# A change to a kernel

A Trainium2 kernel in Tile for eight cores. Each change is traced through the code before it is run; then its result is given, and at the end why.

## The inputs

From the reference program:

~~~python
D_MODEL = 1024
BATCH = 1
SEQ = 256
DEPTH = 2
N_META = 16
EPS = 1e-6
MASK_VALUE = -1e30
SWA_HEADS = 8
SWA_KV_HEADS = 2
SWA_HEAD_DIM = 64
SWA_WINDOW = 128
SWA_BLOCK = 128
MLA_HEADS = 8
MLA_Q_LORA = 384
MLA_KV_LORA = 256
MLA_NOPE_DIM = 64
MLA_ROPE_DIM = 32
MLA_V_DIM = 64
MLA_QUERY_BLOCK = 128
ROPE_THETA = 10000.0
ATTN_ALIGN = 128
ATTN_SPLITS = (SWA_HEADS * SWA_HEAD_DIM, SWA_KV_HEADS * SWA_HEAD_DIM, SWA_KV_HEADS * SWA_HEAD_DIM,
               MLA_Q_LORA, MLA_KV_LORA, MLA_ROPE_DIM)
ATTN_IN = sum(ATTN_SPLITS)
ATTN_MIX = SWA_HEADS * SWA_HEAD_DIM + MLA_HEADS * MLA_V_DIM
GLA_HEADS = 4
GLA_KEY_DIM = D_MODEL // 2
GLA_VALUE_DIM = D_MODEL
GLA_HEAD_K = GLA_KEY_DIM // GLA_HEADS
GLA_HEAD_V = GLA_VALUE_DIM // GLA_HEADS
GLA_GATE_RANK = 16
GLA_GATE_TAU = 16.0
GLA_CHUNK = 64
GLA_SPLITS = (GLA_KEY_DIM, GLA_KEY_DIM, GLA_VALUE_DIM, GLA_VALUE_DIM, GLA_GATE_RANK)
GLA_IN = sum(GLA_SPLITS)
PEER_N_KEYS = 128
PEER_EXPERTS = PEER_N_KEYS ** 2
~~~

The reference program's inputs, by name, type and shape, before any split over the cores:

~~~text
x: bfloat16 [1, 256, 1024]
meta_tokens: bfloat16 [16, 1024]
attn_norm: bfloat16 [1, 1024]
attn_w_in: bfloat16 [1, 1024, 1440]
mla_q_norm: bfloat16 [1, 384]
mla_w_uq: bfloat16 [1, 384, 768]
mla_kv_norm: bfloat16 [1, 256]
mla_w_ukv: bfloat16 [1, 256, 1024]
swa_sinks: bfloat16 [1, 8]
attn_w_out: bfloat16 [1, 1024, 1024]
gla_norm: bfloat16 [1, 1024]
gla_w_in: bfloat16 [1, 1024, 3088]
gla_w_gate: bfloat16 [1, 16, 512]
gla_b_gate: bfloat16 [1, 512]
gla_out_norm: bfloat16 [1, 256]
gla_w_out: bfloat16 [1, 1024, 1024]
ffn_norm: bfloat16 [2, 1024]
peer_w_query: bfloat16 [2, 1024, 1024]
peer_sub_keys: bfloat16 [2, 2, 128, 64]
peer_u: bfloat16 [2, 16384, 1024]
peer_v: bfloat16 [2, 16384, 1024]
final_norm: bfloat16 [1024]
~~~

## The kernel

This version passes the check below. Parts that the changes do not touch are left out, as marked.

~~~python
import ml_dtypes
import numpy as np
# ... lines 3 to 9 stand in the diff
G = [list(range(8))]
EPS = 1e-6
NEG = -1e30
_ALL = ("core_a", "core_b", "hbm")
def input_shard_spec():
    return {
# ... lines 16 to 24 left out
def _tables():
    pos = np.arange(272, dtype=np.float32)
    inv = (np.float32(10000.0) ** (-np.arange(0, 32, 2, dtype=np.float32) / np.float32(32))).astype(np.float32)
    ang = (pos[None, :] * inv[:, None]).astype(np.float32)
    c, s = np.cos(ang).astype(np.float32), np.sin(ang).astype(np.float32)
    cs = np.concatenate([c, c, -s, s], 0).astype(np.float32)
# ... lines 31 to 33 left out
    b = np.zeros((128, 1578), np.float32)
# ... lines 35 to 51 left out
def kernel(tc, ins, outs, dbg=None):
    nc = tc.nc
    V, S, P, GP = nc.vector, nc.scalar, nc.tensor, nc.gpsimd
# ... lines 55 to 58 left out
        if dbg is not None and name in dbg:
            GP.dma_start(out=dbg[name][tuple(slice(0, n) for n in ap.shape)], in_=ap)
    ET = mybir.EngineType
    with (tc.sbuf_pool(name="sb", bufs=1) as sb, tc.psum_pool(name="ps", bufs=1) as psp,
# ... lines 63 to 65 left out
        def enter(name):
            leave()
            cm = tc.tile_pool(name=name, bufs=1, reuse_waits="tile")
# ... lines 69 to 74 left out
        PERS = {"tb", "gst0", "gst", "gv0", "gv", "identf", "iot", "ones", "onef", "epst", "wi", "wg_b", "wgf", "hT0", "h1", "h3",
                "p0h2", "p1h2", "p0xa", "glxa", "p1xa", "ue"}
        def t(shape, dt, name, tag=None, bufs=None):
            kw = {"tag": tag or name}
            if bufs:
                kw["bufs"] = bufs
            pool = sb if name in PERS or name.startswith(("un", "skr", "skT", "wq", "uT", "vt", "wout")) else cur[0]
            return pool.tile(shape, dt, name=name, **kw)
        def ps(shape, name, tag="mm", bufs=3, dt=F32):
            return psp.tile(shape, dt, name=name, tag=tag, bufs=bufs)
# ... lines 85 to 88 left out
        xt0 = t([128, 1024], BF, "xt0")
# ... lines 90 to 93 left out
        v2 = lambda ap: ap.rearrange("(a b) -> a b", b=128)
        win = ins["attn_w_in"][0].rearrange("(a p) c -> p a c", p=128)
        w3 = t([128, 8, 768], BF, "wout_a", tag="wout")[:]
        xT = t([128, 8, 272], BF, "xT")
        w12 = t([128, 8, 192], BF, "w12")
        S.dma_start(out=tb[:, 0:402], in_=tb_d[:, 0:402])
# ... lines 100 to 109 stand in the diff
        nc.sync.dma_start(out=w12[:, :, 128:192], in_=win[:, :, bass.ds(pid // 4 * 64 + 640, 64)])
        gst = t([47, 128], BF, "gst")
        row = 0
        def grow(ap, n):
            nonlocal row
            GP.dma_start(out=gst[row:row + n, :], in_=ap)
            row += n
            return row - n
        g_qn = grow(v2(ins["mla_q_norm"][0]), 3)
# ... lines 119 to 124 stand in the diff
        g_bg = grow(v2(ins["gla_b_gate"][0]), 1)
        NG = row
        cso = t([64, 34], F32, "cso")
        nc.sync.dma_start(out=cso[:, 0:32], in_=cs_d[:, bass.ds(pid * 32 + 16, 32)])
        nc.sync.dma_start(out=cso[:, 32:34], in_=cs_d[:, bass.ds(pid * 2, 2)])
        sk_raw = [t([128, 2, 64], BF, f"skr{l}") for l in range(2)]
        nc.sync.dma_start(out=tb[:, 402:], in_=tb_d[:, 402:])
        uq = t([128, 3, 128], BF, "uq")
        nc.sync.dma_start(out=uq[:, :, 0:96], in_=ins["mla_w_uq"][0].rearrange("(a p) c -> p a c", p=128))
        ukv = t([128, 2, 128], BF, "ukv")
        nc.sync.dma_start(out=ukv[:], in_=ins["mla_w_ukv"][0].rearrange("(a p) c -> p a c", p=128))
# ... lines 136 to 138 left out
        nc.sync.dma_start(out=sink[:], in_=ins["swa_sinks"][0:1, 0:1].to_broadcast([128, 1]))
        idb = tb[:, 0:128]
        ones = t([128, 128], BF, "ones")
        V.memset(ones[:], 1.0)
        onef = t([128, 128], F32, "onef")
        V.memset(onef[:], 1.0)
        epst = t([128, 1], F32, "epst")
        V.memset(epst[:], EPS)
        identf = t([128, 128], F32, "identf")
        V.tensor_copy(identf[:], idb)
        iot = t([128, 128, 16], BF, "iot")
        V.memset(w3[:, :, 704:768], 0.0)
        def after(x, y):
            tc.add_manual_dep(x.ins, y.ins.name, mybir.DependencyInfo(mybir.DependencyClass.Sync, mybir.DependencyReason.DATA), reason="load pacing")
# ... lines 153 to 161 left out
        def load_rows(L, dst, src, step, i0=0, i1=None):
# ... lines 163 to 173 left out
        class Flip:
# ... lines 175 to 186 left out
            def turn(self):
                if self.i == 16:
                    return
                i = self.i
                self.i += 1
                src = self.ue[:, i] if i < self.ne else self.un[i]
                pp = self.pp[i] = ps([128, 8, 128], f"up{self.l}_{i}", tag="tr", bufs=2, dt=BF)
                for d in range(8):
                    P.transpose(pp[:, d, :], src[:, d * 128:(d + 1) * 128], idb)
            def take(self, eng="H"):
                if self.k == self.i:
                    return
                i = self.k
                self.k += 1
                pp = self.pp.pop(i)
                if eng == "H":
                    eng = "VA"[i % 2]
                if eng == "A":
                    S.copy(self.uT[:, i], pp[:])
                else:
                    V.tensor_copy(self.uT[:, i], pp[:])
            def step(self, n=1, eng="H"):
                for _ in range(n):
                    self.turn()
                    self.take(eng)
        def drain(g):
            for _ in g:
                pass
        bc = lambda ap, n: ap.unsqueeze(2).to_broadcast([128, ap.shape[1], n])
        r8 = lambda ap: ap.rearrange("p (r t) -> p r t", r=8)
        KT = ((0, 16), (16, 128), (144, 128))
# ... lines 218 to 221 left out
        def fill(n):
            for _ in range(n):
                P.matmul(warm[:, 0:384], ones[:], tb[:, 0:384], start=True, stop=True)
# ... lines 225 to 244 left out
        lsend = t([128, 7, 2, 34], BF, "lsend")
        GP.memset(lsend[:, 5], 0.0)
        vp = t([128, 2, 3, 128], F32, "vp")
        GP.memset(vp[:], 0.0)
        def flip_x(j):
            c0, n = KT[j]
            pp = ps([128, 8, 128], f"xp{j}", tag="tr", bufs=2, dt=BF)
            for d in range(8):
                P.transpose(pp[:, d, 0:n], XS[j][:, d * 128:(d + 1) * 128], idb[0:n, 0:n])
            return xT[:, :, c0:c0 + n], pp[:, :, 0:n]
        lp = ps([128, 6, 34], "lp", tag="acc", bufs=2)
        for d0 in (0, 4):
            V.tensor_copy(w3[:, d0:d0 + 4, 672:688], w3[:, d0:d0 + 4, 656:672])
            V.tensor_copy(w3[:, d0:d0 + 4, 688:704], w3[:, d0:d0 + 4, 640:656])
            for i in (0, 1, 2, 3, 4, 5):
                for part in (xoh, xol):
                    if i == 0 and d0 == 0 and part is xol:
                        fill(3)
                    for d in range(d0, d0 + 4):
                        P.matmul(lp[:, i, :], w3[:, d, i * 128:(i + 1) * 128], part[:, d, :],
                                 start=d == 0 and i == 0 and part is xoh, stop=d == 7 and i == 5 and part is xol, skip_group_check=True)
            if d0 == 0:
                mop = ps([128, 34], "mop")
                P.matmul(mop[:], onef[:], sdo[:], start=True, stop=True)
                fill(1)
                mo = t([128, 34], F32, "mo")
                V.tensor_scalar(mo[:], mop[:], 1.0 / 1024, EPS, ALU.mult, ALU.add)
                eo = t([128, 34], F32, "eo")
                V.tensor_scalar(eo[:], mo[:], EPS, None, ALU.mult)
                lmo = t([128, 34], F32, "lmo")
# ... lines 275 to 281 stand in the diff
        S.activation(lsq[:], lp[:, 0:5, :], ACT.Square)
        wh = t([128, 8, 192], BF, "wh")
        wl = t([128, 8, 192], BF, "wl")
        def whi(d):
            S.activation(wh[:, d, :], w12[:, d, :], ACT.Copy, scale=gv0[:, d:d + 1])
        def wlo(d):
            return V.scalar_tensor_tensor(wl[:, d, :], w12[:, d, :], gv0[:, d:d + 1], wh[:, d, :], ALU.mult, ALU.subtract)
        for d in range(3):
            whi(d)
        gv = t([128, 48], F32, "gv")
        V.tensor_copy(gv[:, 0:NG], gvp[:, 0:NG])
        ka_ = t([64, 34], F32, "kra")
        V.tensor_tensor(ka_[:], lp[0:64, 5, :], rxo[0:64, :], ALU.mult)
        lsd = t([128, 2, 34], F32, "lsd")
        V.tensor_reduce(lsd[:, 0, :], lsq[:, 0:3].rearrange("p d t -> p t d"), AX.X, ALU.add)
        V.tensor_tensor(lsd[:, 1, :], lsq[:, 3, :], lsq[:, 4, :], ALU.add)
        kb_ = t([64, 34], F32, "krb")
        V.tensor_tensor(kb_[:], ka_[:], cso[:], ALU.mult)
        lg = t([128, 5, 34], F32, "lg")
        V.tensor_tensor(lg[:], lp[:, 0:5, :], bc(gv[:, g_qn:g_qn + 5], 34), ALU.mult)
        x1 = flip_x(1)
        x2 = flip_x(2)
        lsp = ps([128, 2, 34], "lsp")
        P.matmul(lsp[:], onef[:], lsd[:], start=True, stop=True)
        kc_ = t([32, 34], F32, "krc")
        V.tensor_tensor(kc_[:], kb_[0:32, :], kb_[32:64, :], ALU.add)
# ... lines 308 to 312 left out
        S.activation(lln[:], lf[:], ACT.Ln)
        lr = t([128, 2, 34], F32, "lr")
        S.activation(lr[:], lln[:], ACT.Exp, scale=-0.5)
        V.tensor_copy(lsend[0:32, 5, 0, :], kc_[:])
        V.tensor_copy(x1[0][:, 4:8], x1[1][:, 4:8])
        x0 = flip_x(0)
        fill(10)
        V.tensor_copy(x2[0], x2[1])
        V.tensor_tensor(lsend[0:32, 5, 1, :], kc_[:], lsend[0:32, 5, 0, :], ALU.subtract)
        lx = t([128, 5, 34], F32, "lx")
        V.tensor_tensor(lx[:, 0:3], lg[:, 0:3], lr[:, 0:1, :].to_broadcast([128, 3, 34]), ALU.mult)
        V.tensor_tensor(lx[:, 3:5], lg[:, 3:5], lr[:, 1:2, :].to_broadcast([128, 2, 34]), ALU.mult)
        V.tensor_copy(lsend[:, 0:5, 0, :], lx[:])
        V.tensor_tensor(lsend[:, 0:5, 1, :], lx[:], lsend[:, 0:5, 0, :], ALU.subtract)
        lrx = t([128, 8, 7, 2, 34], BF, "lrx")
        tile_mesh_allgather_device(tc, lrx[:].rearrange("p r a b t -> p r (a b t)"), lsend[:].rearrange("p a b t -> p (a b t)"),
                                   "R p f -> S p R f", replica_groups=G)
        GP.iota(iot[:], pattern=[[1, 128], [0, 16]], base=0, channel_multiplier=0, allow_small_or_imprecise_dtypes=True)
        V.tensor_copy(*x0)
        fl0 = Flip(0)
        L0 = Loads(None, 2)
        fl0.load(L0, 0, 4)
        for d in range(3, 8):
            whi(d)
        p1 = ps([128, 272], "p1")
        for d in range(8):
            wi_ = wlo(d)
            if d == 0:
# ... lines 341 to 347 stand in the diff
        fl0.load(L0, 4, 10)
        for l in range(2):
            L0.go(sk_raw[l][:], ins["peer_sub_keys"][l].rearrange("a n k -> n a k"))
        for b in range(2):
            for c in (0, 4):
                L0.go(wout[b * 64:b * 64 + 64, c:c + 4], wsrc[b, :, c:c + 4, :])
        wq0 = t([128, 8, 1024], BF, "wq0", tag="wq")
        for c in range(0, 8, 2):
            L0.go(wq0[:, c:c + 2], ins["peer_w_query"][0][c * 128:(c + 2) * 128, :].rearrange("(a p) c -> p a c", p=128))
        fl0.load(L0, 10, 16)
        wi = t([128, 8, 528], BF, "wi")
        wg_b = t([16, 128], BF, "wg_b")
        gwin = ins["gla_w_in"][0].rearrange("(a p) c -> p a c", p=128)
        L0.go(wi[:, :, 512:528], gwin[:, :, 3072:3088])
        L0.go(wg_b[:], ins["gla_w_gate"][0])
        L0.go(wi[:, :, 0:128], gwin[:, :, bass.ds(pid // 2 * 128, 128)])
        L0.go(wi[:, :, 128:256], gwin[:, :, bass.ds(pid // 2 * 128 + 512, 128)])
        V.tensor_copy(uq[:, :, 96:112], uq[:, :, 80:96])
        V.tensor_copy(uq[:, :, 112:128], uq[:, :, 64:80])
        def window_values(j):
            c0, n = KT[j]
            pv = ps([128, 64], f"pv{j}", tag="tr", bufs=2)
            for d in range(8):
                P.matmul(pv[:], xT[:, d, c0:c0 + 128], wh[:, d, 128:192], start=d == 0, stop=False)
                P.matmul(pv[:], xT[:, d, c0:c0 + 128], wl[:, d, 128:192], start=False, stop=d == 7)
            (V.tensor_copy if j else S.copy)(vp[0:n, 0, j, 0:64], pv[0:n, :])
        fill(2)
# ... lines 375 to 379 left out
        class Head:
# ... lines 381 to 386 left out
            def scores(self, qi):
# ... lines 388 to 390 left out
                sp = self.sp[qi] = ps([128, 272], f"s{qi}{self.a}")
# ... lines 392 to 397 left out
            def exps(self, qi):
                a, sp, mxv = self.a, self.sp[qi], self.mxv[qi]
# ... lines 400 to 430 left out
                tp = ps([128, 3, 128], f"pt{qi}{a}", tag="tr", bufs=2)
# ... lines 432 to 443 left out
                    self.osp = ps([128, 272], f"osp{self.a}", tag="acc", bufs=2)
# ... lines 445 to 448 left out
            def out(self):
                hs = slice(self.a * 64, self.a * 64 + 64)
# ... lines 451 to 456 left out
        def up(w, i0, n, name):
            pp = ps([128, 272], name, tag="acc", bufs=2)
# ... lines 459 to 478 left out
        V.tensor_tensor(kaT[:], p1[64:128, :], rx[64:128, :], ALU.mult)
        S.copy(kbT[0:64, :], pk[0:64, :])
        S.activation(qbT[0:64, :], pq[0:64, :], ACT.Copy, scale=96 ** -0.5)
        hd0 = Head(0, qaT, kaT)
        hd1 = Head(1, qbT, kbT)
        fill(2)
        hd0.scores(1)
        hd0.scores(2)
        V.scalar_tensor_tensor(qr[64:128, :], pq[64:128, :], 96 ** -0.5, cs[64:128, :], ALU.mult, ALU.mult)
        hd0.most(1)
        V.tensor_tensor(qbT[64:96, :], qr[64:96, :], qr[96:128, :], ALU.add)
# ... lines 490 to 492 left out
        S.copy(vT[64:128, :], pk[64:128, :])
        fill(2)
# ... lines 495 to 501 left out
        hd1.scores(2)
        hd1.exps(1)
        f1 = hd0.flip(1)
        fill(1)
        hd1.most(2)
# ... lines 507 to 513 stand in the diff
        hd0.weights(0)
        hd1.exps(0)
        f0 = hd0.flip(0)
        window_values(1)
# ... lines 518 to 524 stand in the diff
            S.copy(vp[0:n, 1, j, 64:128], pv[0:n, :])
        g1 = hd1.flip(1)
        hd0.values(1, *f1)
        g2 = hd1.flip(2)
        hd0.values(2, *f2)
# ... lines 530 to 536 stand in the diff
        hd1.values(0, *g0)
        hd1.out()
        fill(2)
        orx = t([128, 8, 2, 34], BF, "orx")
        tile_mesh_alltoall_device(tc, orx[:].rearrange("p r a t -> p r (a t)"), osend[:].rearrange("p r a t -> p r (a t)"), replica_groups=G)
        skT = []
        for l in range(2):
            pp = ps([128, 128], f"skp{l}", dt=BF)
            P.transpose(pp[:], sk_raw[l][:].rearrange("p a k -> p (a k)"), idb)
            st = t([128, 256], F32, f"skT{l}")
            GP.memset(st[:], 0.0)
            S.copy(st[0:64, 0:128], pp[0:64, :])
            S.copy(st[64:128, 128:256], pp[64:128, :])
            skT.append(st)
        fl0.step(3, "H")
        fill(1)
        fl0.step(1, "H")
        h1 = t([128, 8, 34], F32, "h1")
        for dh in range(2):
            hp = ps([128, 4, 2, 34], f"h1p{dh}", tag="acc", bufs=2)
# ... lines 557 to 560 left out
            V.tensor_tensor(ht[:], hT[:, dh * 4:dh * 4 + 4], hp[:, :, 0, :], ALU.add)
            V.tensor_tensor(h1[:, dh * 4:dh * 4 + 4], ht[:], hp[:, :, 1, :], ALU.add)
        fl0.turn()
        fl0.turn()
        D("h1", h1[:])
        def norm(h, g0, name, nt, low=None, t0=0, tag=None):
            def tt(shape, dt, name_):
                return t(shape, dt, name_, tag=tag and tag + name_[len(name):])
            sq = tt([128, 8, nt], F32, name + "sq")
            S.activation(sq[:], h[:, :, t0:t0 + nt], ACT.Square)
            hg = tt([128, 8, nt], F32, name + "hg")
            V.tensor_tensor(hg[:], h[:, :, t0:t0 + nt], bc(gv[:, g0:g0 + 8], nt), ALU.mult)
            sd = tt([128, nt], F32, name + "sd")
            V.tensor_reduce(sd[:], sq[:].rearrange("p d t -> p t d"), AX.X, ALU.add)
            qh = ql = None
            if low is not None:
                qh = tt([128, 8, nt], BF, name + "qh")
                S.copy(qh[:], hg[:])
                if low:
                    ql = tt([128, 8, nt], BF, name + "ql")
                    V.tensor_tensor(ql[:], hg[:], qh[:], ALU.subtract)
            sp = ps([128, nt], name + "sp")
            P.matmul(sp[:], onef[:], sd[:], start=True, stop=True)
            ln = tt([128, nt], F32, name + "ln")
            S.activation(ln[:], sp[:], ACT.Ln, bias=epst[:], scale=1.0 / 1024)
            r = tt([128, nt], F32, name + "r")
            S.activation(r[:], ln[:], ACT.Exp, scale=-0.5)
# ... lines 588 to 596 stand in the diff
                self.gi = gi
                self.l, self.k, self.q, self.t0, self.n, self.R, self.mcol, self.scol = l, f"p{l}g{gi}", q, t0, n, R, mcol, scol
            def tk(self, shape, dt, name, bufs=2):
                return t(shape, dt, self.k + name, tag="tk" + name, bufs=bufs)
            def first(self, s):
                R = self.R
                vals, ix, rep = self.tk([128, 2, 16], F32, "v"), self.tk([128, 3, 16], U32, "ix"), self.tk([128, 256], F32, "rep")
# ... lines 604 to 606 left out
                for step in range(5):
                    for p in range(2):
                        sp, rp, lo, hi = sps[p], rps[p], vals[0:R, p, 0:8], vals[0:R, p, 8:16]
                        if step == 0:
                            V.max(lo, sp)
                        elif step == 1:
                            V.match_replace(rp, lo, sp, -3e38)
                        elif step == 2:
                            V.max(hi, rp)
                        elif step == 3:
                            V.max_index(ix[0:R, p, 0:8], lo, sp)
                        else:
                            V.max_index(ix[0:R, p, 8:16], hi, rp)
                        yield
                self.idr = self.tk([128, 2, 16, 16], BF, "idr")
                S.copy(self.idr[0:R], ix[0:R, 0:2, :].unsqueeze(3).to_broadcast([R, 2, 16, 16]))
            def second(self):
# ... lines 624 to 645 left out
                eq, em, X = self.tk([128, 2, 16, 16], BF, "eq", 1), self.tk([128, 2, 16, 16], BF, "em", 1), self.tk([128, 2, 16], BF, "X")
# ... lines 647 to 699 left out
                    wp = ps([128, 4, 128], f"{self.k}wp{c}", tag="tr", bufs=2)
# ... lines 701 to 718 left out
            def down(self, vt, d0, d1, w0=0, w1=None):
                w1 = w1 or self.w
                for d in range(d0, d1, 2):
                    yp = ps([128, 2, w1 - w0], f"{self.k}yp{w0}_{d}", tag="acc", bufs=2)
# ... lines 723 to 738 left out
            def total(self, h, h2):
                n, t0 = self.w // 8, self.t0
                sp = ps([128, 8, n], self.k + "sum")
                for rr in range(8):
                    P.matmul(sp[:], idb, self.yr[:, rr], start=rr == 0, stop=rr == 7)
                return V.tensor_tensor(h2[:, :, t0:t0 + n], h[:, :, t0:t0 + n], sp[:], ALU.add)
        def peer(l, h, nt, wq, fl, g0, late, after_v, fin=None):
            nm = f"p{l}"
            qh, ql, r, hi = norm(h, g0, nm + "n", nt, low=l == 0)
            xa = gather(hi, nm, nt)
            while fl.k < fl.i:
                fl.take()
            S.preload_act_table_set("gelu_apprx_tanh_and_others")
            parts = [qh, ql] if l == 0 else [qh]
            M0 = nt == 34
            ld = []
            vt = Tiles(f"v{l}", ins["peer_v"][l])
            qp = ps([128, 8, nt], nm + "qp", tag="acc", bufs=2)
            for hh in range(8):
                k = 0
                for d in range(8):
                    for part in parts:
                        mm = P.matmul(qp[:, hh, :], wq[:, d, hh * 128:(hh + 1) * 128], part[:, d, :], start=k == 0, stop=k == 8 * len(parts) - 1)
                        k += 1
                if M0 and hh == 3:
                    ld.append(Loads(mm))
                    vt.load(ld[0], 0, fl.i // 2 * 2)
            groups = [(0, 16, 128, 146, 128), (16, 16, 128, 146, 128)]
            if nt == 34:
                groups.append((32, 2, 16, 274, 144))
            rt = []
            for gi, (t0, n, R, mcol, scol) in enumerate(groups):
                q = t([128, 8, n], F32, f"{nm}q{gi}")
                V.tensor_tensor(q[:], qp[:, :, t0:t0 + n], r[:, t0:t0 + n].unsqueeze(1).to_broadcast([128, 8, n]), ALU.mult)
# ... lines 773 to 778 stand in the diff
            ga = t([128, 16, 8, nt], BF, nm + "ga")
            clock = [0.0, 1.0]
            vn = [2 * len(vt.buf)]
            def acts():
                for i in range(16):
                    ap_ = ps([128, 8, nt], f"{nm}ac{i}")
                    for d in range(8):
                        mm = P.matmul(ap_[:], fl.uT[:, i, d, :], xa[:, :, d, :], start=d == 0, stop=d == 7)
                    S.activation(ga[:, i], ap_[:], ACT.Gelu_apprx_tanh)
                    more = fl.i < 16
                    fl.step(1, "A")
                    clock[1] += 0.5 * more
                    if not ld:
                        ld.append(Loads(mm))
                    L = ld[0]
                    nv = fl.i // 2 * 2
                    if nv > vn[0]:
                        vt.load(L, vn[0], nv)
                        vn[0] = nv
                    yield
# ... lines 799 to 805 stand in the diff
                for _ in main:
                    clock[0] += cost
                    for g in list(live):
                        if next(g, live) is live:
                            live.remove(g)
                        else:
                            clock[0] += cost
                    while clock[1] <= clock[0]:
                        if next(act, None) is None:
                            pass
                        clock[1] += 1.11
                for g in live:
                    run(g)
            run(A.first(sab[:, 0, :]))
            run(A.second(), B.first(sab[:, 1, :]))
            if M:
                run(M.first(sm_), cost=0.02)
            run(A.spread(), cost=1.45 if M else 1.3)
            am = A.matrix()
            for _ in range(2):
                next(am)
                next(am)
                next(act, None)
# ... lines 829 to 835 stand in the diff
            bs = B.spread()
            next(bs)
            drain(act)
            A.weigh(ga, 8)
            drain(bs)
            av = A.down(vt, 0, 8)
            bm = B.matrix()
            for _ in range(3):
                next(av)
            next(bm)
            next(bm)
            next(av)
            drain(bm)
            h2 = t([128, 8, nt], F32, nm + "h2")
            if M:
                drain(M.second())
                next(av)
                next(av)
                next(av)
                ms = M.spread()
                next(ms)
                drain(av)
                drain(ms)
                drain(M.matrix())
                A.send()
            else:
                drain(av)
                A.send()
            S.preload_act_table_set("natural_log_exp_and_others")
            B.weigh(ga, 0)
# ... lines 866 to 877 stand in the diff
            if M:
                M.weigh(ga, 0)
                M.weigh(ga, 8)
# ... lines 881 to 901 stand in the diff
        nxt = {}
        def late0(L):
            nxt["fl"] = Flip(1, 8)
            L.go(wi[:, :, 256:384], gwin[:, :, bass.ds(pid * 128 + 1024, 128)])
            L.go(wi[:, :, 384:512], gwin[:, :, bass.ds(pid * 128 + 2048, 128)])
            nxt["fl"].early(L, 0, 2)
        def late1(gate):
            L = Loads(gate)
            nxt["fl"].early(L, 2, 8)
            nxt["wout"] = t([128, 8, 1024], BF, "wout1", tag="wout")
            nxt["wq"] = t([128, 8, 1024], BF, "wq1", tag="wq")
            load_rows(L, nxt["wout"], ins["gla_w_out"][0], 2)
            load_rows(L, nxt["wq"], ins["peer_w_query"][1], 2)
# ... lines 915 to 945 stand in the diff
        az = t([128, 272], F32, "az")
        S.activation(az[:], zp[:], ACT.Abs, bias=bg)
        ez = t([128, 272], F32, "ez")
        S.activation(ez[:], az[:], ACT.Exp, scale=-1.0)
        lz = t([128, 272], F32, "lz")
        S.activation(lz[:], ez[:], ACT.Ln, bias=1.0)
        mz = t([128, 272], F32, "mz")
        V.tensor_scalar(mz[:], zp[:], bg, 0.0, ALU.add, ALU.min)
        fl1.turn()
        fl1.turn()
        fl1.take("V")
        fl1.take("A")
        la = t([128, 272], F32, "la")
# ... lines 959 to 966 stand in the diff
        d1 = t([128, 272], F32, "d1")
        S.activation(d2[:], bcu[:], ACT.Exp, scale=-1.0 / 16)
# ... lines 969 to 1026 stand in the diff
        gsd = t([128, 8, 96], BF, "gsd")
# ... lines 1028 to 1043 stand in the diff
        ro = t([128, 4, 32], F32, "ro")
        S.activation(ro[:], rol[:], ACT.Exp, scale=-0.5)
# ... lines 1046 to 1052 stand in the diff
                P.matmul(h3p[:, d, :], wout1[:, s, d * 128:(d + 1) * 128], on[:, s, :], start=s == 0, stop=s == 7)
        h3 = t([128, 8, 32], F32, "h3")
        V.tensor_tensor(h3[:], h2[:, :, 0:32], h3p[:], ALU.add)
        fl1.turn()
        fl1.turn()
        D("h3", h3[:])
# ... lines 1059 to 1072 stand in the diff
        peer(1, h3, 32, nxt["wq"], fl1, g_f1, (lambda L: None,) * 2, lambda: None, finish)
        leave()
~~~

## The check

Each version is built for the chip and then run in the instruction-level simulator with its race detector on. The run must end, and the outputs must be finite and agree with the reference within bounds. A version can fail by a data race, a semaphore race, a deadlock, NaN or inf, wrong values, a read of memory that it has not written, or a refusal by the build. The simulator fills memory that was never written with NaN and refuses most reads of bytes that still belong to an earlier tile. Tile gives a tile its slot at its first write; tiles of one tag take their slots in the order in which the code first writes them, while other ready work may be reordered; a deadlock over slots is found when the kernel is built.

## Change 1, to the kernel above

~~~diff
--- before.py
+++ after.py
@@ -3,7 +3,8 @@
 import concourse.bass as bass
 from concourse import mybir
 from concourse.kernels.custom_comms.mesh import tile_mesh_allgather_device, tile_mesh_alltoall_device
-F32, BF, U32 = mybir.dt.float32, mybir.dt.bfloat16, mybir.dt.uint32
+F32, BF, U32, I32 = mybir.dt.float32, mybir.dt.bfloat16, mybir.dt.uint32, mybir.dt.int32
+KEEP = -129
 ACT = mybir.ActivationFunctionType
 ALU = mybir.AluOpType
 AX = mybir.AxisListType
@@ -100,10 +101,9 @@
         nc.sync.dma_start(out=xo[0:32, :], in_=ins["x"][0, bass.ds(pid * 32, 32), :])
         nc.sync.dma_start(out=xo[32:34, :], in_=ins["meta_tokens"][bass.ds(pid * 2, 2), :])
         S.dma_start(out=gst0[:], in_=v2(ins["attn_norm"][0]))
-        for d in (0, 4):
-            S.dma_start(out=w3[:, d:d + 4, 0:672], in_=win[:, d:d + 4, 768:1440])
+        S.dma_start(out=xt0[:], in_=ins["x"][0, 0:128, :])
         S.dma_start(out=xm[:], in_=ins["meta_tokens"][:, :])
-        nc.sync.dma_start(out=xt0[:], in_=ins["x"][0, 0:128, :])
+        nc.sync.dma_start(out=w3[:, 0:4, 0:672], in_=win[:, 0:4, 768:1440])
         nc.sync.dma_start(out=xt1[:], in_=ins["x"][0, 128:256, :])
         nc.sync.dma_start(out=w12[:, :, 0:64], in_=win[:, :, bass.ds(pid * 64, 64)])
         nc.sync.dma_start(out=w12[:, :, 64:128], in_=win[:, :, bass.ds(pid // 4 * 64 + 512, 64)])
@@ -119,6 +119,7 @@
         g_kn = grow(v2(ins["mla_kv_norm"][0]), 2)
         g_f0 = grow(v2(ins["ffn_norm"][0]), 8)
         g_gl = grow(v2(ins["gla_norm"][0]), 8)
+        GP.dma_start(out=w3[:, 4:8, 0:672], in_=win[:, 4:8, 768:1440])
         g_f1 = grow(v2(ins["ffn_norm"][1]), 8)
         g_fi = grow(v2(ins["final_norm"][:]), 8)
         g_on = grow(v2(ins["gla_out_norm"][0]), 1)
@@ -275,7 +276,7 @@
                 S.activation(lmo[:], mo[:], ACT.Ln)
                 rxo = t([128, 34], F32, "rxo")
                 S.activation(rxo[:], lmo[:], ACT.Exp, scale=-0.5)
-                S.copy(lsend[:, 6].rearrange("p a t -> p (a t)").bitcast(F32), rxo[:])
+                V.tensor_scalar(lsend[:, 6].rearrange("p a t -> p (a t)").bitcast(I32), rxo[:].bitcast(I32), KEEP, None, ALU.bitwise_and)
         gvp = ps([128, 48], "gvp", dt=BF)
         P.transpose(gvp[:, 0:NG], gst[0:NG, :], idb[0:NG, 0:NG])
         lsq = t([128, 5, 34], F32, "lsq")
@@ -341,7 +342,7 @@
                 L0.q = [wi_] * 3
             P.matmul(p1[:], wh[:, d, 0:128], xT[:, d, :], start=d == 0, stop=False)
             P.matmul(p1[:], wl[:, d, 0:128], xT[:, d, :], start=False, stop=d == 7)
-            if d in (1, 3, 5, 7):
+            if d == 4:
                 fl0.step(1, "A")
         wout = t([128, 8, 1024], BF, "wout0", tag="wout")
         wsrc = ins["attn_w_out"][0].rearrange("(b h p) n -> b p h n", b=2, p=64)
@@ -507,7 +508,8 @@
         hd0.weights(2)
         hd1.exps(2)
         hd1.scores(0)
-        fill(6)
+        fl0.step(1, "A")
+        fill(2)
         f2 = hd0.flip(2)
         fill(2)
         hd1.most(0)
@@ -518,7 +520,7 @@
         hd1.weights(1)
         window_values(2)
         hd1.weights(2)
-        fill(2)
+        fl0.step(1, "A")
         for j, (c0, n) in enumerate(KT):
             pv = ps([128, 64], f"pvb{j}", tag="mm")
             P.transpose(pv[0:n, :], vT[64:128, c0:c0 + n], identf[64:128, 64:128])
@@ -530,7 +532,8 @@
         hd1.weights(0)
         hd0.values(0, *f0)
         g0 = hd1.flip(0)
-        fill(5)
+        fl0.step(1, "A")
+        fill(2)
         hd1.values(1, *g1)
         hd0.out()
         hd1.values(2, *g2)
@@ -588,9 +591,10 @@
             hi = tt([128, 8, nt], BF, name + "hi")
             V.tensor_tensor(hi[:], hg[:], r[:].unsqueeze(1).to_broadcast([128, 8, nt]), ALU.mult)
             return qh, ql, r, hi
-        def gather(hi, name, nt):
-            xa = t([128, 8, 8, nt], BF, name + "xa", tag="xa", bufs=2)
-            tile_mesh_allgather_device(tc, xa[:].rearrange("p r a t -> p r (a t)"), hi[:].rearrange("p a t -> p (a t)"), "R p f -> S p R f", replica_groups=G)
+        def gather(hi, name, nt, xa=None):
+            if xa is None:
+                xa = t([128, 8, 8, nt], BF, name + "xa", tag="xa", bufs=2)[:]
+            tile_mesh_allgather_device(tc, xa.rearrange("p r a t -> p r (a t)"), hi[:].rearrange("p a t -> p (a t)"), "R p f -> S p R f", replica_groups=G)
             return xa
         class Route:
             def __init__(self, l, gi, q, t0, n, R, mcol, scol):
@@ -773,6 +777,7 @@
                 rt.append(Route(l, gi, q[:].rearrange("p a b -> p (a b)"), t0, n, R, mcol, scol))
             A, B = rt[0], rt[1]
             M = rt[2] if nt == 34 else None
+            fl.turn()
             sab = ps([128, 2, 256], nm + "sab", tag="acc", bufs=2)
             P.matmul(sab[:, 0, :], A.q, skT[l][:], start=True, stop=True)
             P.matmul(sab[:, 1, :], B.q, skT[l][:], start=True, stop=True)
@@ -799,7 +804,8 @@
             if M:
                 sm_ = ps([128, 256], nm + "sm", tag="acc", bufs=2)
                 P.matmul(sm_[0:16, :], M.q, skT[l][:], start=True, stop=True)
-            fl.step(2, "A")
+            fl.take("A")
+            fl.step(1, "A")
             act = acts()
             def run(main, *others, cost=0.25):
                 live = list(others)
@@ -829,7 +835,7 @@
                 clock[1] += 1.7
             drain(am)
             late[0](ld[0])
-            run(B.second(), cost=0.3)
+            run(B.second(), cost=0.3 if M else 0.34)
             A.room()
             B.room(M)
             late[1](A.weigh(ga, 0))
@@ -866,12 +872,13 @@
             B.weigh(ga, 8)
             bn = 8 * B.n
             bv = B.down(vt, 0, 4, 0, bn)
-            if fin:
+            if not M:
                 next(bv)
                 next(bv)
                 next(bv)
                 A.total(h, h2)
                 f0 = fin(0, h2)
+                next(f0)
                 next(bv)
                 next(f0)
             drain(bv)
@@ -881,21 +888,27 @@
                 drain(B.down(vt, 0, 4, bn))
             bv = B.down(vt, 4, 8)
             next(bv)
-            if not fin:
+            if M:
                 next(bv)
-            if fin:
+                A.total(h, h2)
+                f0 = fin(0, h2)
+                next(bv)
+                next(f0)
+            else:
                 drain(f0)
-            else:
-                A.total(h, h2)
             drain(bv)
             B.send()
+            drain(f0)
             nf = after_v()
             if nf:
                 nf.step(2)
-                fill(4)
+                nf.turn()
             B.total(h, h2)
-            fill(5)
-            if fin:
+            if nf:
+                nf.turn()
+                fill(2)
+            else:
+                fill(5)
                 drain(fin(1, h2))
             return h2
         wgf = t([16, 128], F32, "wgf")
@@ -915,31 +928,43 @@
         def after_v0():
             return nxt["fl"]
         enter("peer0")
-        h2 = peer(0, h1, 34, wq0, fl0, g_f0, (late0, late1), after_v0)
+        gxt = t([128, 2176], BF, "glxa", tag="xa", bufs=2)
+        gxa = [gxt[:, 0:1024].rearrange("p (r a t) -> p r a t", r=8, a=8), gxt[:, 1024:2176].rearrange("p (r a t) -> p r a t", r=8, a=8)]
+        def first_half(g, h):
+            _, _, _, hi = norm(h, g_gl, "gna", 16, tag="p0n")
+            yield
+            yield
+            gather(hi, "gla", 16, gxa[0])
+        h2 = peer(0, h1, 34, wq0, fl0, g_f0, (late0, late1), after_v0, first_half)
         D("h2", h2[:])
         enter("gla")
         wout1 = nxt["wout"]
-        _, _, _, hi = norm(h2, g_gl, "gn", 34)
-        xa = gather(hi, "gl", 34)
+        _, _, _, hi = norm(h2, g_gl, "gn", 18, t0=16)
+        gather(hi, "gl", 18, gxa[1])
+        fl1 = nxt["fl"]
+        fl1.take("A")
         V.tensor_copy(wgf[:], wg_b[:])
         rst = t([128, 272], F32, "rst")
         V.tensor_copy(rst[:], tb[:, 402:674])
-        fl1 = nxt["fl"]
-        fl1.step(2)
-        fill(3)
-        fl1.step(2)
-        def gproj(c0, n, name, tag="mm"):
+        fl1.take("V")
+        gps = {}
+        for name, c0, n, tag in (("ggp", 512, 16, "mm"), ("gqp", 0, 128, "mm"), ("gkp", 128, 128, "mm"), ("gvp", 256, 128, "acc"), ("grp", 384, 128, "acc")):
             pp = ps([128, 8, 34], name, tag=tag, bufs=3 if tag == "mm" else 2)
             for d in range(8):
-                mm = P.matmul(pp[0:n], wi[:, d, c0:c0 + n], xa[:, :, d, :], start=d == 0, stop=d == 7)
+                P.matmul(pp[0:n, :, 0:16], wi[:, d, c0:c0 + n], gxa[0][:, :, d, :], start=d == 0, stop=False, skip_group_check=True)
+            gps[name] = (pp, c0, n)
+        def gproj(name):
+            pp, c0, n = gps[name]
+            for d in range(8):
+                mm = P.matmul(pp[0:n, :, 16:34], wi[:, d, c0:c0 + n], gxa[1][:, :, d, :], start=False, stop=d == 7, skip_group_check=True)
             return pp, mm
-        gp_, gmm = gproj(512, 16, "ggp")
+        gp_, gmm = gproj("ggp")
         L1 = Loads(gmm)
         fl1.load(L1, 8, 16)
         g1 = t([16, 272], F32, "g1")
         V.tensor_copy(r8(g1[:, 16:272]), gp_[0:16, :, 0:32])
         S.copy(r8(g1[:, 0:16]), gp_[0:16, :, 32:34])
-        qp, _ = gproj(0, 128, "gqp")
+        qp, _ = gproj("gqp")
         zp = ps([128, 272], "gzp")
         P.matmul(zp[:], wgf[:], g1[:], start=True, stop=True)
         bg = gv[:, g_bg:g_bg + 1]
@@ -959,8 +984,11 @@
         V.tensor_tensor(la[:], mz[:], lz[:], ALU.subtract)
         bcu = t([128, 272], F32, "bcu")
         V.tensor_tensor_scan(bcu[:], rst[:], la[:], 0.0, ALU.mult, ALU.add)
-        kp, _ = gproj(128, 128, "gkp")
-        vpp, _ = gproj(256, 128, "gvp", "acc")
+        kp, _ = gproj("gkp")
+        vpp, _ = gproj("gvp")
+        rp, _ = gproj("grp")
+        rc = t([128, 256], F32, "rc")
+        V.tensor_scalar(r8(rc[:]), rp[:, :, 0:32], -80.0, None, ALU.max)
         CH = ((0, 16), (16, 64), (80, 64), (144, 64), (208, 64))
         vTb = t([128, 272], BF, "vTb")
         d2 = t([128, 272], F32, "d2")
@@ -969,58 +997,55 @@
         S.activation(d1[:], bcu[:], ACT.Exp, scale=1.0 / 16)
         S.copy(r8(vTb[:, 16:272]), vpp[:, :, 0:32])
         S.copy(r8(vTb[:, 0:16]), vpp[:, :, 32:34])
+        er = t([128, 256], F32, "er")
+        S.activation(er[:], rc[:], ACT.Exp, scale=-1.0)
+        l1 = t([128, 256], F32, "l1")
+        S.activation(l1[:], er[:], ACT.Ln, bias=1.0)
         kdb = t([128, 272], BF, "kdb")
         V.tensor_tensor(r8(kdb[:, 16:272]), kp[:, :, 0:32], r8(d2[:, 16:272]), ALU.mult)
         V.tensor_tensor(r8(kdb[:, 0:16]), kp[:, :, 32:34], r8(d2[:, 0:16]), ALU.mult)
         qd = t([128, 256], BF, "qd")
         V.scalar_tensor_tensor(r8(qd[:]), qp[:, :, 0:32], 128 ** -0.5, r8(d1[:, 16:272]), ALU.mult, ALU.mult)
-        rp, _ = gproj(384, 128, "grp", "acc")
-        rc = t([128, 256], F32, "rc")
-        V.tensor_scalar(r8(rc[:]), rp[:, :, 0:32], -80.0, None, ALU.max)
-        er = t([128, 256], F32, "er")
-        S.activation(er[:], rc[:], ACT.Exp, scale=-1.0)
-        l1 = t([128, 256], F32, "l1")
-        S.activation(l1[:], er[:], ACT.Ln, bias=1.0)
-        sg = t([128, 256], F32, "sg")
-        S.activation(sg[:], l1[:], ACT.Exp, scale=-1.0)
         ktp = ps([64, 4, 128], "ktp", tag="tr", bufs=2, dt=BF)
-        for n, (c0, m) in enumerate(CH[:4]):
-            P.transpose(ktp[0:m, n, :], kdb[:, c0:c0 + m], idb)
+        CT = (0, 16, 80, 144, 208)
+        for n, c0 in enumerate(CT[:4]):
+            P.transpose(ktp[:, n, :], kdb[:, c0:c0 + 64], idb)
         vch = t([64, 5, 128], BF, "vch")
         vtp = ps([64, 5, 128], "gvtp", tag="tr", bufs=2, dt=BF)
-        for n, (c0, m) in enumerate(CH):
-            P.transpose(vtp[0:m, n, :], vTb[:, c0:c0 + m], idb)
+        for n, c0 in enumerate(CT):
+            P.transpose(vtp[:, n, :], vTb[:, c0:c0 + 64], idb)
         atp = ps([64, 4, 64], "atp")
         for n in range(4):
             P.matmul(atp[:, n, :], kdb[:, 16 + n * 64:80 + n * 64], qd[:, n * 64:n * 64 + 64], start=True, stop=True)
         keT = t([64, 4, 128], BF, "keT")
-        V.tensor_copy(keT[0:16, 0, :], ktp[0:16, 0, :])
-        V.tensor_copy(keT[:, 1:4, :], ktp[:, 1:4, :])
-        S.copy(vch[0:16, 0, :], vtp[0:16, 0, :])
-        S.copy(vch[:, 1:5, :], vtp[:, 1:5, :])
+        V.tensor_copy(keT[:], ktp[:])
+        S.copy(vch[:], vtp[:])
+        sg = t([128, 256], F32, "sg")
+        S.activation(sg[:], l1[:], ACT.Exp, scale=-1.0)
         atm = t([64, 4, 64], BF, "atm")
         V.tensor_tensor(atm[:], atp[:], tb[0:64, 674:738].unsqueeze(1).to_broadcast([64, 4, 64]), ALU.mult)
-        rg = t([128, 256], F32, "rg")
-        V.scalar_tensor_tensor(r8(rg[:]), rp[:, :, 0:32], gv[:, g_on:g_on + 1], r8(sg[:]), ALU.mult, ALU.mult)
         fill(2)
         up_ = ps([128, 4, 128], "gup")
         for n, (c0, m) in enumerate(CH[:4]):
             P.matmul(up_[:, n, :], keT[0:m, n, :], vch[0:m, n, :], start=True, stop=True)
         sf = t([128, 4, 128], F32, "sf")
         sbf = t([128, 4, 128], BF, "sbf")
-        V.tensor_copy(sf[:, 0, :], up_[:, 0, :])
         for n in range(4):
             c0, m = CH[n]
             dec = d1[:, c0 + m - 1:c0 + m]
+            if n == 0:
+                V.tensor_copy(sf[:, 0, :], up_[:, 0, :])
             S.activation(sbf[:, n, :], sf[:, n, :], ACT.Copy, scale=dec)
             if n < 3:
                 V.scalar_tensor_tensor(sf[:, n + 1, :], sf[:, n, :], dec, up_[:, n + 1, :], ALU.mult, ALU.add)
+        rg = t([128, 256], F32, "rg")
+        V.scalar_tensor_tensor(r8(rg[:]), rp[:, :, 0:32], gv[:, g_on:g_on + 1], r8(sg[:]), ALU.mult, ALU.mult)
         fill(3)
         op_ = ps([128, 256], "gop", tag="tr", bufs=2)
         for n in range(4):
             P.matmul(op_[:, n * 64:n * 64 + 64], vch[:, n + 1, :], atm[:, n, :], start=n == 0, stop=False, skip_group_check=True)
         for n in range(4):
-            fill(1)
+            fill(1 if n else 2)
             P.matmul(op_[:, n * 64:n * 64 + 64], sbf[:, n, :], qd[:, n * 64:n * 64 + 64], start=False, stop=n == 3, skip_group_check=True)
         osq = t([128, 256], BF, "osq")
         S.activation(osq[:], op_[:], ACT.Square)
@@ -1028,16 +1053,17 @@
         V.tensor_tensor(gsd[:, :, 0:32], r8(op_[:]), r8(rg[:]), ALU.mult)
         ssp = ps([128, 256], "gssp")
         P.matmul(ssp[:], ones[:], osq[:], start=True, stop=True)
-        S.copy(gsd[:, :, 32:64], r8(ssp[:]))
-        V.tensor_tensor(gsd[:, :, 64:96], r8(ssp[:]), gsd[:, :, 32:64], ALU.subtract)
+        V.tensor_scalar(gsd[:, :, 32:96].bitcast(I32), r8(ssp[:].bitcast(I32)), KEEP, None, ALU.bitwise_and)
         grx = t([128, 8, 96], BF, "grx")
         tile_mesh_alltoall_device(tc, grx[:], gsd[:], replica_groups=G)
-        fl1.step(2)
-        fill(5)
-        sa = t([128, 8, 32], F32, "sa")
-        V.tensor_tensor(sa[:], grx[:, :, 32:64], grx[:, :, 64:96], ALU.add)
+        fl1.turn()
+        fl1.turn()
+        fl1.take("A")
+        fl1.take("V")
+        fl1.turn()
+        fill(2)
         sb2 = t([128, 4, 32], F32, "sb2")
-        sav = sa[:].rearrange("p (h f) t -> p h f t", f=2)
+        sav = grx[:, :, 32:96].bitcast(F32).rearrange("p (h f) t -> p h f t", f=2)
         V.tensor_tensor(sb2[:], sav[:, :, 0, :], sav[:, :, 1, :], ALU.add)
         rol = t([128, 4, 32], F32, "rol")
         S.activation(rol[:], sb2[:], ACT.Ln, bias=epst[:], scale=1.0 / 256)
@@ -1046,7 +1072,8 @@
         on = t([128, 8, 32], BF, "on")
         V.tensor_tensor(on[:].rearrange("p (h f) t -> p h f t", f=2), grx[:, :, 0:32].rearrange("p (h f) t -> p h f t", f=2),
                         ro[:].unsqueeze(2).to_broadcast([128, 4, 2, 32]), ALU.mult)
-        fill(6)
+        fl1.take("V")
+        fill(3)
         h3p = ps([128, 8, 32], "h3p", tag="acc", bufs=2)
         for d in range(8):
             for s in range(8):
@@ -1059,14 +1086,26 @@
         enter("peer1")
         def finish(g, h):
             nm = f"fn{g}"
-            _, _, _, yb = norm(h, g_fi, nm, 16, t0=g * 16, tag="fn")
+            tt = lambda shape, dt, name: t(shape, dt, nm + name, tag="fn" + name)
+            hs = h[:, :, g * 16:g * 16 + 16]
+            hg, sq, sd = tt([128, 8, 16], F32, "hg"), tt([128, 8, 16], F32, "sq"), tt([128, 16], F32, "sd")
+            V.tensor_tensor(hg[:], hs, bc(gv[:, g_fi:g_fi + 8], 16), ALU.mult)
+            S.activation(sq[:], hs, ACT.Square)
+            V.tensor_reduce(sd[:], sq[:].rearrange("p d t -> p t d"), AX.X, ALU.add)
             yield
-            yp = [ps([16, 4, 128], f"{nm}yp{i}", dt=BF) for i in range(2)]
+            yp = [ps([16, 4, 128], f"{nm}yp{i}") for i in range(2)]
             for d in range(8):
-                P.transpose(yp[d // 4][:, d % 4, :], yb[:, d, :], idb)
-            yo = t([16, 8, 128], BF, nm + "yo", tag="fnyo")
-            V.tensor_copy(yo[:, 0:4], yp[0][:])
-            S.copy(yo[:, 4:8], yp[1][:])
+                if d == 4:
+                    sp = ps([16, 1], nm + "sp", tag="tr", bufs=2)
+                    P.matmul(sp[:], sd[:], onef[:, 0:1], start=True, stop=True)
+                P.transpose(yp[d // 4][:, d % 4, :], hg[:, d, :], identf[:])
+            ln, r = tt([16, 1], F32, "ln"), tt([16, 1], F32, "r")
+            S.activation(ln[:], sp[:], ACT.Ln, bias=epst[0:16], scale=1.0 / 1024)
+            S.activation(r[:], ln[:], ACT.Exp, scale=-0.5)
+            yo = tt([16, 8, 128], BF, "yo")
+            V.tensor_scalar(yo[:, 0:4], yp[0][:], r[:], None, ALU.mult)
+            S.activation(yo[:, 4:8], yp[1][:], ACT.Copy, scale=r[:])
+            yield
             yall = t([128, 8, 1024], BF, ("wout_y", "wq_y")[g], tag=("wout", "wq")[g])[0:16]
             tile_mesh_allgather_device(tc, yall, yo[:].rearrange("p a b -> p (a b)"), "R p f -> S p R f", replica_groups=G)
             nc.sync.dma_start(out=outs[0][0].rearrange("(r g p) f -> g p r f", g=2, p=16)[g], in_=yall)
~~~

### Trace

1. Inventory, in diff order.
- Header: `I32`, `KEEP = -129`.
- Loads: `xt0` moves to the ACT queue, `w3[:, 0:4]` to SP, `w3[:, 4:8]` to Pool.
- `lsend[:, 6]`: a VectorE masked copy replaces `S.copy`.
- `fl0` flips: one at `d == 4`, three more inside attention (tag "tr"); some `fill`s go.
- `gather` takes an optional `xa` AP.
- peer: `fl.turn()` before `sab`, then take plus step; cost 0.34 without M; `fin` runs in both layers, split differently.
- `glxa` becomes one [128, 2176] tile with two views; `first_half` normalises and gathers 16 columns, the gla part 18.
- gla: five projections in two halves, later parts reordered, 64-wide chunk-0 transposes, `ssp` sent as masked fp32 words.
- `finish`: fp32 transposes, [16,1] statistics.

2. Does the load move leave any byte of `w3` unwritten or written twice? The column range 0:672 goes to d 0:4 by SP and 4:8 by Pool; the memset covers 704:768 and VectorE copies 672:704. The writes are disjoint, and the shapes [128,4,672] match on both sides. Tile puts waits on the readers, so the queue change creates no unordered access. `xt0` is still written once, before `flip_x(0)` or whichever `XS` reader uses it.

3. What does AND with -129 do? -129 is 0xFFFFFF7F, which clears bit 7 of each word. Seen as bf16, the low half has bit 7 as its lowest exponent bit, so that half can never look like inf or NaN. The relative change of the fp32 value is at most 2^7/2^23 = 2^-16, comparable to the hi/lo bf16 split used for its neighbours. The Trainium skill states that in raw-bit mode streams and immediates pass as raw patterns, so the int32 AND is exact. `lsend` row 6 starts at element 408, byte 816, a multiple of 4, and 68 bf16 make 34 words, equal to `rxo`.

4. `gsd[:, :, 32:96].bitcast(I32)`: 64 bf16 become 32 words; the row step 96 becomes 48 and offset 32 becomes 16, all whole. The input `ssp` is PSUM read as a 4-byte type, the output is SBUF: legal for VectorE, with a single PSUM input. The receiver views `grx[:, :, 32:96]` as F32, [128,8,32], which is the shape that `sa` had. The old hi plus lo sum is replaced consistently.

5. Flip counts for `fl0`, which matter to `vt.load(ld[0], 0, fl.i // 2 * 2)`. Before: 4 + 3 + 1 + 2 turns = 10. After: 1 + 1 + 1 + 1 + 3 + 1 + 2 = 10. The first, index 0, reads from load 0..4, as do 1 to 3; the later ones use 4..10. Each new step is turn then take, so one "tr" slot is freed at once. Whether `Head.flip` evacuates its `pt` tile inside itself lies in left-out lines; two successive `flip` calls with `window_values` between them already need that.

6. In peer, the leading `while fl.k < fl.i` empties both "tr" slots; `fl.turn()` then holds one across `sab` and `sm_`, which use "acc"; `fl.take("A")` frees it and one step follows. Net two flips, as before. No printed "tr" tile stands between them.

7. `fl1`: `nf.step(2)` gives i=k=2; two turns give i=4, k=2, filling both "tr" slots. What is emitted before the takes? `B.total` ("mm"), `norm` ("mm") and a gather; none needs "tr". `fl1.take("A")` and `take("V")` give 4. The pair near `az` gives 6. After `grx`: turn, turn, take, take, turn gives i=9, k=8; the take gives 9; the last two turns give 11. `op_`, `ktp` and `gvtp` have their readers earlier, so slots are free. Index 8 reads `un[8]`, loaded by `fl1.load(L1, 8, 16)`. Indices 2 and 3 read `ue`, loaded by `early(L, 2, 8)` in `late1`, earlier in the code.

8. Does 11 rather than 12 starve peer 1? The drain gives 11, turn and step give 13. `acts` trip 0 reads `uT[:, 0]` and steps to 14, so nv=14; trip 2 reaches 16 and nv=16. All 16 `vt` blocks load, and no `uT[:, i]` is read before its take.

9. The generators. Peer 0: `bv` over 4..8 gets three nexts. The 0..4 range, also two trips, already stood four nexts, so three do not exhaust it. `next(f0)` runs the norm after `A.total` has written h2 columns 0:16, exactly those read. `drain(f0)` after `B.send()` passes the second yield and gathers. Peer 1: first next computes hg, sq, sd; second the transposes; the later drain gathers; the extra `drain(f0)` is on a finished generator. `fin(1, h2)` follows `B.total`.

10. Shared tags of `first_half`: "gnasq"[3:] is "sq", giving "p0nsq", the same tag that peer 0's norm used. The slot is [128,8,34], larger than needed. The old readers of these shared tags (among them the `q` products and the `hi` gather) all lie earlier, so no cycle of slots forms.

11. `glxa`: 1024 + 1152 = 2176 elements, with 8·8·16 and 8·8·18 matching the rearranges. The slot order by first write is p0xa, glxa, p1xa; with two slots p1xa takes p0xa's, whose readers in `acts` have ended. The second norm reads 16:34. `B.total` writes from 16 with `w // 8` columns; `B.room(M)` setting that width is left out, but the base's reading of all 34 columns of h2 requires it.

12. Split accumulation. First half: `start=d == 0` on columns 0:16 clears the bank's bits in the written quadrants and sets those columns. The second half has start False: at d=0 the bits of 16:34 are clear, so it overwrites; d=1..7 add. The Trainium skill says bits are per quadrant and column, and the columns are disjoint. Each tile has its own bank (8·34·4 = 1088 bytes), so no other start intervenes. TensorE matmuls run in issue order, and d=0 of the first half is issued first.

13. Slots there: ggp, gqp, gkp fill "mm"; gvp, grp fill "acc". `gzp` is the next "mm" tile and needs ggp, whose readers `g1` precede it and need only the second gather. `gnsp` comes before all five. `atp` follows `kdb` and `qd`, and `h3p` follows the `vpp` copies. No wait points backwards.

14. Chunk-0 transposes read `kdb[:, 0:64]`, written through 0:16 and 16:272; rows 16..63 of the result are copied but `keT[0:m]` uses 16. All of `ktp` and `vtp` is written, so the full copies read no unwritten bytes.

15. `finish`: `hg` fp32 [128,16] with `identf` gives [16,128] in fp32; four make 2 KiB, one bank. `sp` is in a different bank, lhsT `sd` [128,16], rhs [128,1], output [16,1]. `r` [16,1] is an fp32 pointer scalar on both engines, and bias `epst[0:16]` matches partitions. The product h·g·r equals the old `yb`. Two "mm" tiles and one "tr" are free at both calls.

16. Weighing: no fault was found. The riskiest access is the second-half projection onto columns 16:34, closed by `start=d == 0` on a bank of its own, with bits clear there. Residual risk lies in hidden lines, such as `down`'s yields, and the 3-D bitcasts at build. The forecast is a pass.

Verdict before the run: it passes the check (chance of passing: 82 in 100).

### Result

The version passed the check.

## Why change 1 passed

A near version produced NaN or inf:

~~~text
concourse.bass_interp.WorkerFailure: Worker process crashed during simulation: 2 (exit code 1), 4 (exit code 1), 7 (exit code 1)
Worker 2 raised bass_rust.NonfiniteError: gsd_2348 has 128 nan elements, 1.0416666666666665%
(The other workers' errors are in this exception's `raised`, and on stderr.)
~~~

From that version to this one (the hunks that bear on the fault; 14 others are left out):

~~~diff
--- before.py
+++ after.py
@@ -4,5 +4,6 @@
 from concourse import mybir
 from concourse.kernels.custom_comms.mesh import tile_mesh_allgather_device, tile_mesh_alltoall_device
-F32, BF, U32 = mybir.dt.float32, mybir.dt.bfloat16, mybir.dt.uint32
+F32, BF, U32, I32 = mybir.dt.float32, mybir.dt.bfloat16, mybir.dt.uint32, mybir.dt.int32
+KEEP = -129
 ACT = mybir.ActivationFunctionType
 ALU = mybir.AluOpType
@@ -276,5 +277,5 @@
                 rxo = t([128, 34], F32, "rxo")
                 S.activation(rxo[:], lmo[:], ACT.Exp, scale=-0.5)
-                S.copy(lsend[:, 6].rearrange("p a t -> p (a t)").bitcast(F32), rxo[:])
+                V.tensor_scalar(lsend[:, 6].rearrange("p a t -> p (a t)").bitcast(I32), rxo[:].bitcast(I32), KEEP, None, ALU.bitwise_and)
         gvp = ps([128, 48], "gvp", dt=BF)
         P.transpose(gvp[:, 0:NG], gst[0:NG, :], idb[0:NG, 0:NG])
@@ -1050,10 +1054,13 @@
         ssp = ps([128, 256], "gssp")
         P.matmul(ssp[:], ones[:], osq[:], start=True, stop=True)
-        S.copy(gsd[:, :, 32:96].bitcast(F32), r8(ssp[:]))
+        V.tensor_scalar(gsd[:, :, 32:96].bitcast(I32), r8(ssp[:].bitcast(I32)), KEEP, None, ALU.bitwise_and)
         grx = t([128, 8, 96], BF, "grx")
         tile_mesh_alltoall_device(tc, grx[:], gsd[:], replica_groups=G)
-        fl1.step(2)
         fl1.turn()
         fl1.turn()
+        fl1.take("A")
+        fl1.take("V")
+        fl1.turn()
+        fill(2)
         sb2 = t([128, 4, 32], F32, "sb2")
         sav = grx[:, :, 32:96].bitcast(F32).rearrange("p (h f) t -> p h f t", f=2)
~~~

The easiest place to break is the fp32 word carried inside a bf16 tile. `gsd[:, :, 32:96]` holds 32 fp32 sums per destination as 64 bf16 elements, and the low half of each word is arbitrary mantissa bits. If its bits 14 to 7 are all ones, that half reads as a bf16 inf or NaN, although the fp32 value is finite.

`V.tensor_scalar(gsd[:, :, 32:96].bitcast(I32), ..., KEEP, None, ALU.bitwise_and)` clears bit 7, the lowest exponent bit of the low half, so no such pattern remains. The cost is at most 2^-16 relative. The Trainium skill says bit-vector operations pass raw bits.

The near version wrote `S.copy(gsd[:, :, 32:96].bitcast(F32), r8(ssp[:]))`. Its message names `gsd_2348` with 128 nan elements at 1.0417%, so 12288 elements were checked: 128 × 96, one destination's slice. Likely that is one column: `ones[:]` as the stationary operand makes every partition's sum equal, so one bad low half repeats 128 times.

The rule comes from the message: bf16 elements are tested for finiteness. The receiver only bitcasts to F32, so the bytes would do no harm on a chip (not run).

The earlier passing kernel sent `rxo` unmasked in `lsend[:, 6]`; no line protected it, likely only its values. It sent `ssp` as a bf16 value plus a remainder.

The trace in hindsight. Step 3 decided it: bit 7 is the low half's "lowest exponent bit, so that half can never look like inf or NaN". It says this for the mask in general; step 4 checks only layout and legality for `gsd`, where the near version failed. Step 16 ranks the split projection as riskiest, while the shown failure was in the sent words.



Recounted: row 6 starts at element 408, byte 816; before its `peer` call, `fl0` has made ten turns and `fl1` eleven. Steps 5, 11 and 16 lean on left-out lines (`Head.flip`, `B.room`, the yields of `down`). The pass settles that the build accepts the bitcasts and that no slot deadlock arises.

To carry over. When fp32 words are moved inside a bf16 tile that the simulator checks for finiteness, check that the low half of each word cannot have all exponent bits set, and that the mask's precision loss is acceptable.
